# A change to a kernel

A Trainium2 kernel in raw Bass. Each change is traced through the code before it is run; then its result is given, and at the end why.

## The inputs

From the reference program:

~~~python
D_MODEL = 1024
BATCH = 1
SEQ = 256
DEPTH = 1
CTX_LEN = 256
GRID_W = 64
D_MIX = D_MODEL
RW_WIDTH = D_MIX // 2
RW_HEAD = 64
RW_HEADS = RW_WIDTH // RW_HEAD
DECAY_LORA = 64
AAA_LORA = 64
MLA_WIDTH = D_MIX - RW_WIDTH
MLA_HEADS = 8
QK_NOPE = 64
QK_ROPE = 32
QK_DIM = QK_NOPE + QK_ROPE
V_HEAD = MLA_WIDTH // MLA_HEADS
Q_LORA = 384
KV_LORA = 256
AXIS_DIM = QK_ROPE // 2
ROPE_THETA = 10000.0
Q_BLOCK = 128
NORM_EPS = 1e-6
LNX_EPS = 64e-5
ATTN_SCALE = QK_DIM ** -0.5
N_SHIFT = 3 * RW_WIDTH + 2 * DECAY_LORA + 2 * AAA_LORA
MLA_LAT = Q_LORA + KV_LORA + QK_ROPE
D_IN = N_SHIFT + RW_WIDTH + MLA_LAT + MLA_WIDTH
SPLITS = (N_SHIFT, N_SHIFT + RW_WIDTH, N_SHIFT + RW_WIDTH + MLA_LAT)
DEPTH_2 = 2
CHUNK = 64
N_META = 16
N_HEADS = 8
N_KV_HEADS = 2
HEAD_DIM = 128
KV_GROUP = N_HEADS // N_KV_HEADS
ATTN_WIDTH = N_HEADS * HEAD_DIM
IDX_HEADS = 8
IDX_DIM = 64
TOPK_MAX = 256
Q_BLOCK_2 = 64
RNN_WIDTH = D_MODEL
RNN_BLOCKS = 8
RNN_BLOCK_DIM = RNN_WIDTH // RNN_BLOCKS
def setup_inputs(seed=0):
    out = dict(first_inputs(seed))
    for name, value in second_inputs(seed + 1).items():
        if name != "x":
            out[name + "_2"] = value
    return out
def setup_inputs(seed=0):
    import zlib
    import numpy as np
    out = dict(_drawn_inputs(seed))
    spreads = {}
    factors = {'rw_w2': 7.85,
     'rw_a0': 3.393,
     'rw_kk': 3.256,
     'rw_ka': 3.158,
     'rw_lnx_g': 2.97,
     'rw_lnx_b': 4.525,
     'mla_q_norm_g': 8.0,
     'mla_kv_norm_g': 5.397,
     'mix_norm_g_2': 2.793,
     'q_norm_g_2': 8.0,
     'k_norm_g_2': 8.0,
     'rnn_ba_2': 8.0,
     'rnn_bx_2': 8.0,
     'conv_dw_b_2': 4.258,
     'conv_ln_g_2': 6.856,
     'conv_ln_b_2': 6.216,
     'ffn_norm_g_2': 4.344}
    for name, (base, spread) in spreads.items():
        noise = np.random.default_rng([zlib.crc32(name.encode()), seed]).standard_normal(out[name].shape)
        drawn = base * np.exp(spread * noise) if base else spread * noise
        out[name] = jnp.asarray(drawn.astype(out[name].dtype))
    for name, factor in factors.items():
        out[name] = (out[name] * factor).astype(out[name].dtype)
    return out
~~~

## The kernel

This version passes the check below. Parts that the changes do not touch are left out, as marked.

~~~python
from contextlib import ExitStack
import numpy as np
import concourse.bass as bass
from concourse import mybir
F32 = mybir.dt.float32
ALU = mybir.AluOpType
ACT = mybir.ActivationFunctionType
AX_X = mybir.AxisListType.X
P = 128
D = 1024
KD = D // P
TX = 256
T1 = 2 * TX
META = 16
T2 = TX + META
EPS = 1e-6
LNX_EPS = 64e-5
CH = 64
NCH = T1 // CH
MLA_SCALE = 96 ** -0.5
DECAY = float(np.exp(-0.5))
ATT_SCALE = P ** -0.5
IDX_SCALE = 512 ** -0.5
TOPK = 64
BIG = 1e30
TAKEN = -3e38
LAYERS = 2
FT = 22
# ... lines 29 to 36 stand in the diff
    0, 2, 3, 11, 15, 16, 17, 21, 25, 26, 38, 42, 46, 50, 54, 76, 87)
LSTREAM = [*range(3), *range(13, 21), *range(3, 13), *range(22, 26), 21, *range(26, 87)]
QI_M, KI_M, CV_M, Q_M, K_M, V_M, XR_M, YG_M, GA_M, GT_M, END_M = (
    0, 4, 5, 21, 29, 31, 33, 41, 49, 65, 89)
QT = [(0, META), (META, P), (META + P, P)]
KT = [(0, P), (P, P), (2 * P, T2 - 2 * P)]
KEYS = [META, META + P, T2]
SEEN = [(0, META), (META + 64, META + P), (META + 192, T2)]
def key_tiles(t):
    return [(at, min(n, KEYS[t] - at)) for at, n in KT if at < KEYS[t]]
CONST0 = [("ident", 128), ("ones", 128)]
CONST1 = [("blk", 128), ("perm32", 32), ("mcos", TX), ("msin", TX), ("mask", 256),
          ("lev", 384), ("restart", T1)]
CONST2 = [("perm128", 128), ("perm64", 128), ("cosa", T2), ("sina", T2), ("cosi", T2), ("sini", T2),
          ("adm", 3 * T2)]
PARAM1 = [("norm_g", 8), ("ada_b", 24), ("c", 16), ("mu", 28), ("w0", 8), ("a0", 8), ("kk", 4), ("ka", 4),
# ... lines 53 to 66 left out
def along(ap, n):
    return ap.unsqueeze(2).broadcast_to((ap.shape[0], ap.shape[1], n))
def build(nc, x_h, const0_h, const1_h, const2_h, param1_h, param2_h, meta_h, w1_h, w2_h, out_h):
    with ExitStack() as ctx:
        def sb(name, shape):
            return ctx.enter_context(nc.sbuf_tensor(name, shape, F32))
        def sem(name):
            return ctx.enter_context(nc.semaphore(name))
        PS = ctx.enter_context(nc.psum_tensor("PS", [P, 8, 512], F32))
        ring = sb("ring", [P, RING, SLOT])
# ... lines 77 to 81 left out
        smalls = sb("smalls", [P, 256])
# ... lines 83 to 89 left out
        def cut(base, *shape):
            n = int(np.prod(shape))
            assert base + n <= ARENA, (base, n)
            return shaped(arena[:, base:base + n], *shape)
        def small(base, *shape):
            n = int(np.prod(shape))
            assert base + n <= 256, (base, n)
            return shaped(smalls[:, base:base + n], *shape)
# ... lines 98 to 100 left out
        ident, ones = const(c0, CONST0, "ident"), const(c0, CONST0, "ones")
# ... lines 102 to 109 left out
        norm_g, ada_b = const(par, PARAM1, "norm_g"), const(par, PARAM1, "ada_b")
        c_in, mu = const(par, PARAM1, "c"), const(par, PARAM1, "mu", 2, 14)
        w0, a0 = const(par, PARAM1, "w0", 2, 4), const(par, PARAM1, "a0", 2, 4)
        kk_g, ka, rk = const(par, PARAM1, "kk"), const(par, PARAM1, "ka"), const(par, PARAM1, "rk")
        lnx_g, lnx_b = const(par, PARAM1, "lnx_g"), const(par, PARAM1, "lnx_b")
        mq_g, mkv_g, final_g = (const(par, PARAM1, n) for n in ("q_g", "kv_g", "final_g"))
        XT = cut(0, KD, T1)
        KK = XT[:, :, 0:TX]
        REST = cut(4096, 11, TX)
        KVL = cut(6912, 3, T1)
        HT = cut(24832, KD, T1)
        ROWS = cut(33024, 24 * P)
        SQ1 = cut(12544, KD, T1)
        RS1 = cut(8448, T1)
        SH = cut(8448, 14, T1)
        BON = cut(8448 + 12 * T1, 4, TX)
# ... lines 126 to 131 stand in the diff
        DT, GATES = cut(33024, 2, 4, 512), (cut(37120, 4, T1), cut(28928, 4, T1))
        WDIAG = cut(28928, 2, 4, P)
        TA, TB = (cut(33024 + i * 2048, 4, T1) for i in range(2))
        QM, KM, VM = cut(24832, 8, TX), cut(26880, 8, T1), cut(30976, 4, 512)
        PTM, PM, MT1 = cut(37120, 2, 4, TX), cut(10496, 4, 512), cut(10496, 3, 512)
        LSQ, LSK = cut(28928, 3, TX), cut(29696, 2, T1)
        lent = ring[:, :, :].rearrange("p a b -> p (a b)")
        def lend(i, *shape):
            return shaped(lent[:, 512 * i:512 * i + int(np.prod(shape))], *shape)
        VU = lend(0, NCH, 4, 2, CH)
        XL = [lend(at, 2, 4, CH) for at in range(8, 12)] + [cut(38144, 2, 4, CH)]
        ZW = lend(12, 2, 2, 2, 4, CH)
        AS, RH, P1 = cut(11520, 2, 4, CH), cut(12032, 2, 4, CH), cut(38656, 2, 2 * CH)
        BKN = cut(24832, 2, 2, 4, 128)
        MKA, MRB, MRK = cut(26880, 2, 2, 4, CH), cut(27904, 2, 2, 4, CH), cut(28928, 2, 2, 4, CH)
        ST, SP = cut(29952, 2, 2, 4, CH), cut(7424, 2, 4, CH)
# ... lines 148 to 154 stand in the diff
        adm = const(cst, CONST2, "adm", 3, T2)
        q2 = [{n: const(par2[:, l, :], PARAM2, n) for n, _ in PARAM2} for l in range(LAYERS)]
        conv_w = [const(par2[:, l, :], PARAM2, "conv_w", KD, 4) for l in range(LAYERS)]
        dw_w = [const(par2[:, l, :], PARAM2, "dw_w", KD, 31) for l in range(LAYERS)]
        NT = cut(0, KD, T2)
        AT = cut(0, KD, T2)
        QIb = cut(2176, 4, T2)
        KIb = cut(3264, T2)
        Qb = cut(3536, KD, T2)
        Kb = cut(5712, 2, T2)
        Vb = cut(6256, 3, 256)
        XR = cut(7024, KD, T2 + 3)
        YG = cut(9224, KD, T2)
        CVA = cut(11400, KD, T2 + 30)
        CVG = cut(13816, KD, T2)
        GT = cut(15992, 24, T2)
# ... lines 171 to 179 left out
        GH = U4
        DEC = cut(7024, KD, T2)
        RSF, MIX, COSR, SINR, SQS, SQF = (RS2[:, i, :] for i in range(1, 7))
        MG = RG
        MTB = IG
        SG = cut(22520, 2, T2)
        KSW = SG[:, 0, :]
        WI, M8 = small(0, 2, 8), small(16, 8)
        WT, VR = TQ[64:72, 3, :], SB[:, 0:2, :]
        NM, SM, RSM = small(24, 4), small(28, 4), small(32, 4)
        CF, NCF, L1, L2, L3, L4 = (small(40 + 8 * i, 8) for i in range(6))
        EPSB = small(96, 1)
        CSQ = cut(11400, KD, T2)
        CSUM = TQ[:, 1:3, :]
        consts_in, consts1_in, params_in, x_in = (
            sem("consts_in"), sem("consts1_in"), sem("params_in"), sem("x_in"))
# ... lines 196 to 204 stand in the diff
        mq_made, mq_kept, mk_made, mk_kept, mv_made, mv_kept = (
            sem("mq_made"), sem("mq_kept"), sem("mk_made"), sem("mk_kept"), sem("mv_made"), sem("mv_kept"))
        swap_made, roped = sem("swap_made"), sem("roped")
        ms_made, ms_max, ms_exp, mp_ready, mpt_made, mpt_kept, mo_made, mo_kept = (
            sem("ms_made"), sem("ms_max"), sem("ms_exp"), sem("mp_ready"), sem("mpt_made"),
            sem("mpt_kept"), sem("mo_made"), sem("mo_kept"))
        shifted, tanh_ready, bias_ready, lora_made, lora_kept = (
            sem("shifted"), sem("tanh_ready"), sem("bias_ready"), sem("lora_made"), sem("lora_kept"))
        dir_ready, gates_scaled = sem("dir_ready"), sem("gates_scaled")
        kk_sq, kk_sums, kk_var, kk_root = sem("kk_sq"), sem("kk_sums"), sem("kk_var"), sem("kk_root")
        pool_keys = sem("pool_keys")
        keys_ready, bon_in, bon_sums = sem("keys_ready"), sem("bon_in"), sem("bon_sums")
        steps_over, vt_made, vt_kept = sem("steps_over"), sem("vt_made"), sem("vt_kept")
        zeroed = [sem(f"zeroed{i}") for i in range(66)]
        SCAN_COUNTS = dict(
            a_made=NCH, a_kept=NCH, first_masked=NCH, first_ready=NCH, b_made=NCH, b_kept=NCH, t_made=NCH, t_kept=NCH, xl_ready=5 * NCH, z_ready=4 * NCH,
# ... lines 221 to 225 left out
        pn_in, pn_mean, pn_sq, pn_var, pn_root, rw_ready = (
            sem("pn_in"), sem("pn_mean"), sem("pn_sq"), sem("pn_var"), sem("pn_root"), sem("rw_ready"))
        x1_made, x1_kept = sem("x1_made"), sem("x1_kept")
        fn_sq, fn_sums, fn_root = sem("fn_sq"), sem("fn_sums"), sem("fn_root")
        def weights(n, *shape):
            return shaped(ring[:, n % RING, 0:int(np.prod(shape))], *shape)
        def slot_wait(pe, n):
            pe.wait_ge(slot_in[n % RING], 16 * (n // RING + 1))
        def halves(h):
            return slice(64 * h, 64 * h + 64)
# ... lines 236 to 242 left out
        for i in range(14):
            WIN_TILES.append((P, T1, USH[:, i % 4, :], ACT.Copy))
        for i in range(4):
            WIN_TILES.append((P, TX, REST[:, i, :], ACT.Silu))
        for i in range(3):
            WIN_TILES.append((P, TX, REST[:, 4 + i, :], ACT.Copy))
        for i in range(2):
            WIN_TILES.append((P, T1, KVL[:, i, :], ACT.Copy))
        WIN_TILES.append((32, T1, KVL[64:96, 2, :], ACT.Copy))
        for i in range(4):
            WIN_TILES.append((P, TX, REST[:, 7 + i, :], ACT.Silu))
        def keep_mla(act, j):
# ... lines 255 to 258 left out
            nc.scalar.activation(PTM[:, h % 2, :, P * t:P * t + P],
                                 PS[:, 6 + j % 2, :].rearrange("p (s q) -> p s q", s=4),
                                 ACT.Copy).then_inc(mpt_kept, 1)
# ... lines 262 to 279 left out
        consts2_in, params2_in, fm_ready, fn_added, mix_in, h_made = (
            sem("consts2_in"), sem("params2_in"), sem("fm_ready"), sem("fn_added"), sem("mix_in"), sem("h_made"))
        out_in = sem("out_in")
# ... lines 283 to 286 left out
            prob=6, pt_made=6, pt_kept=6, o_made=8, o_kept=8, conv_sum_in=1, conv_sum=1, conv_cent=1, conv_sq=1, conv_sq_in=1,
            conv_sq_sum=1, conv_root=1, conv_normed=1, conv_out=1, br_made=32, br_kept=32, merged=1, gate_made=FT,
            gate_kept=FT, up_made=FT, up_kept=FT, down_used=FT // 2, down_made=KD, h_added=KD)
        L = dict(zip(LAYER_COUNTS, zeroed))
        BASE = [{name: l * n + (SPENT[i] if i < len(SPENT) else 0) for i, (name, n) in enumerate(LAYER_COUNTS.items())}
                for l in range(LAYERS)]
        def slot_of(l, n):
            return R1 + l * N2 + n
        def lslot(l, n, *shape):
            return shaped(ring[:, slot_of(l, n) % RING, :], *shape)
        def lslot_wait(pe, l, n):
            pe.wait_ge(slot_in[slot_of(l, n) % RING], 16 * (slot_of(l, n) // RING + 1))
        def first_token(l):
            return META if l == LAYERS - 1 else 0
        def rounds(l):
            return [(t, g) for t in range(3) for g in range(2) if t or l < LAYERS - 1]
# ... lines 303 to 310 stand in the diff
                sp.wait_ge(x1_made, 2 * (n - WO1) + 2)
            else:
                l, i = divmod(n - R1, N2)
                B = BASE[l]
                for first, last, tile in ((QI_S, KW_S, QI_M), (CV_S, GA_S, CV_M), (GT_S, OR_S, GT_M)):
                    if first <= i < last:
                        sp.wait_ge(L["made"], B["made"] + tile + 2 * (i - first) + 2)
                for one, tile in ((KW_S, CV_M), (GA_S, GT_M)):
                    if i == one:
                        sp.wait_ge(L["made"], B["made"] + tile)
                if OR_S <= i < FF_S:
                    sp.wait_ge(L["br_made"], B["br_made"] + 2 * (i - OR_S) + 2)
                elif FF_S <= i < DN_S:
                    sp.wait_ge(L["up_made"], B["up_made"] + 2 * ((i - FF_S) // 2) + 2)
                elif i >= DN_S:
                    sp.wait_ge(L["down_used"], B["down_used"] + i - DN_S + 1)
        def sync_layers(sp):
            for n in range(R1, R1 + LAYERS * N2):
                slot_free(sp, n - RING)
                sp.dma_start(ring[:, n % RING, :], w2_h[(n - R1) // N2, LSTREAM[(n - R1) % N2]]).then_inc(slot_in[n % RING], 16)
            for f in range(0, KD, 2):
                sp.wait_ge(L["h_added"], BASE[LAYERS - 1]["h_added"] + f + 2)
                sp.dma_start(out_h[:, f:f + 2, :], H[:, f:f + 2, META:T2]).then_inc(out_in, 16)
            sp.wait_ge(out_in, 16 * KD // 2)
        def tensor_layers(pe, l):
            mm = nc.tensor.matmul
            B, NW = BASE[l], slice(0, T2)
            NQ = slice(first_token(l), T2)
            def sum_parts(src, bank, nw, done):
                mm(PS[:, bank, nw], ones, src[:, nw], start=True, stop=True).then_inc(done, 1)
            def norm_sums(nth, bank, nw):
                pe.wait_ge(L["added"], B["added"] + nth + 1)
                sum_parts(SQS, bank, nw, L["sums"])
# ... lines 344 to 355 left out
            for m in range(4):
# ... lines 357 to 364 left out
                if m == 0 and l == 0:
                    pe.wait_ge(fn_added, 1)
                    sum_parts(SQF, 4, slice(META, T2), fn_sums)
# ... lines 368 to 376 left out
            for i in range(8):
                if i == 1:
                    pe.wait_ge(L["kept"], B["kept"] + KI_M + 1)
                    for t in range(2):
                        last = nc.tensor.transpose(PS[:, 4, 8 * t:8 * t + 8], WT[:, META + P * t:META + P * t + P],
                                                   ident[64:72, 64:72])
                    last.then_inc(L["wi_made"], 1)
                if 2 <= i < 6:
                    t, g = divmod(i - 2, 2)
                    nk = slice(0, KEYS[t + 1])
# ... lines 387 to 403 left out
            for i in range(4):
                if i == 3:
                    pe.wait_ge(L["qk_read"], B["qk_read"] + 3)
                    pe.wait_ge(L["kept"], B["kept"] + V_M + 2)
                    for t, (at, n) in enumerate(KT):
                        for g in range(2):
                            last = nc.tensor.transpose(PS[0:n, 4 + t, P * g:P * g + P], VR[:, g, at:at + n], ident)
# ... lines 411 to 433 left out
            for r, (t, g) in enumerate(R):
# ... lines 435 to 443 left out
                for j in range(4):
                    for s, (at, n) in enumerate(key_tiles(t)):
                        last = nc.tensor.transpose(PS[0:n, 4 + j, P * s:P * s + rows], SB[0:rows, j, at:at + n],
                                                   ident[0:rows, 0:rows])
# ... lines 448 to 451 left out
            for g in range(2):
                if g:
                    pe.wait_ge(L["o_kept"], B["o_kept"] + 4)
                for j in range(4):
                    for s, (first, _) in enumerate(SEEN):
                        seen = slice(max(first, first_token(l)), T2)
# ... lines 458 to 526 left out
        def scalar_layers(act, l):
            a = nc.scalar.activation
            B, NW, q2l = BASE[l], slice(0, T2), q2[l]
            Q0 = first_token(l)
            NQ = slice(Q0, T2)
# ... lines 532 to 556 left out
            for i in range(4):
                keep(QI_M + i, QIb[:, i, NQ], ACT.Copy)
            def swap_halves(out, src, n):
                for lo in range(0, src.shape[0], 2 * n):
                    a(out[lo:lo + n], src[lo + n:lo + 2 * n], ACT.Copy, scale=-1.0)
                    last = a(out[lo + n:lo + 2 * n], src[lo:lo + n], ACT.Copy)
                return last
            act.wait_ge(L["made"], B["made"] + KI_M + 1)
            a(WT, PS[64:72, KI_M % 4, NW], ACT.Copy)
            for h in range(2):
                last = a(KIb[halves(h), :], PS[0:64, KI_M % 4, NW], ACT.Copy)
# ... lines 568 to 571 left out
            for i in range(8):
                if i == 1:
                    act.wait_ge(L["wi_made"], B["wi_made"] + 1)
                    a(WI.rearrange("p t h -> p (t h)"), PS[:, 4, 0:16], ACT.Copy).then_inc(L["wi_kept"], 1)
                if 2 <= i < 6:
                    nk = slice(0, KEYS[(i - 2) // 2 + 1])
# ... lines 578 to 581 left out
                for f in range(2):
                    m = CV_M + 2 * i + f
                    c = 2 * (i // 2) + f
                    if i % 2 == 0:
                        keep(m, CVA[:, c, 30:], ACT.Copy, nw=NW)
                    else:
                        keep(m, CVG[:, c, :], ACT.Sigmoid, nw=NW)
            for i in range(8):
                keep(Q_M + i, Qb[:, i, NQ], ACT.Copy)
            for i in range(2):
                keep(K_M + i, Kb[:, i, :], ACT.Copy, nw=NW)
# ... lines 593 to 596 left out
            for i in range(2):
                keep(V_M + i, VR[:, i, :], ACT.Copy, nw=NW)
            for i in range(8):
                if i == 7:
                    for t, (_, rows) in enumerate(KT):
                        act.wait_ge(L["v_turned"], B["v_turned"] + t + 1)
                        a(Vb[0:rows, t, :], PS[0:rows, 4 + t, 0:256], ACT.Copy).then_inc(L["v_kept"], 1)
                keep(XR_M + i, XR[:, i, 3:], ACT.Copy, nw=NW)
# ... lines 605 to 634 left out
            for r, (t, g) in enumerate(R):
# ... lines 636 to 647 left out
                for j in range(4):
                    h = 4 * g + j
                    whole = sum(n == P for _, n in key_tiles(t))
                    if whole:
                        last = a(PT[:, 0:whole, h, first:first + rows],
                                 PS[:, 4 + j, 0:P * whole].rearrange("p (s q) -> p s q", q=P), ACT.Copy)
                    for s, (_, n) in enumerate(key_tiles(t)):
                        if n < P:
                            last = a(PT[0:n, s, h, first:first + rows], PS[0:n, 4 + j, P * s:P * s + rows], ACT.Copy)
# ... lines 657 to 666 left out
            for h in range(8):
                act.wait_ge(L["o_made"], B["o_made"] + h + 1)
                a(AT[:, h, NQ], PS[:, 4 + h % 4, NQ], ACT.Copy).then_inc(L["o_kept"], 1)
# ... lines 670 to 698 left out
        def vector_layers(dve, l):
# ... lines 700 to 702 left out
            B, NW, q2l = BASE[l], slice(0, T2), q2[l]
            Q0 = first_token(l)
            NQ = slice(Q0, T2)
# ... lines 706 to 788 left out
            for i in range(4):
                t, g = divmod(i, 2)
                nk = slice(0, KEYS[t + 1])
# ... lines 792 to 858 left out
            for r, (t, g) in enumerate(R):
# ... lines 860 to 874 left out
                tt(s, s, along(RSM[0:rows], nk), ALU.mult).then_inc(L["prob"], 1)
                conv_work(min(at + 2, to), to)
                if len(R) == 6:
                    if r == 1:
                        rnn_inputs()
                    elif r in (2, 3):
                        rnn_scan(4 * (r - 2), 4 * (r - 1))
                elif r == 0:
                    rnn_inputs()
                elif r in (1, 2):
# ... lines 885 to 887 left out
        def vector_branches(dve, l):
# ... lines 889 to 892 left out
            NQ = slice(first_token(l), T2)
            for i in range(32):
# ... lines 895 to 909 left out
                elif b < 3:
# ... lines 911 to 939 left out
        def heads(c):
            return slice(CH * c, CH * c + CH)
        def scan_values(pe):
            for n in range(NCH):
                for c in range(4):
                    for h in range(2):
                        last = nc.tensor.matmul(PS[halves(1 - h), 4 + n // 2, 256 * (n % 2) + CH * c:256 * (n % 2) + CH * c + CH],
                                                SH[halves(h), 8 + c, CH * n:CH * n + CH], ident[halves(h), halves(h)],
# ... lines 948 to 959 left out
        def chunk_exps(act, n, d, bank):
            S = SCAN[d]
            act.wait_ge(S["sums_made"], n + 1)
            sums = PS[:, bank, :].rearrange("p (c s t) -> p c s t", c=4, s=2)
            nc.scalar.activation(PC[:, d, :, chunk_at(d, n)], sums[:, :, 1, CH - 1 if d == 0 else 0], ACT.Exp, scale=-DECAY)
            nc.scalar.activation(AR[n % 3][:, d].rearrange("p c s t -> p (c s t)"), PS[:, bank, :], ACT.Exp, scale=-DECAY)
# ... lines 966 to 976 left out
        def tensor_scan(pe):
            mm = nc.tensor.matmul
            each = [(q, h) for q in range(4) for h in range(2)]
            def first_products(n, d):
# ... lines 981 to 985 left out
                elif n:
# ... lines 987 to 1003 left out
            def turn(n, d):
# ... lines 1005 to 1010 left out
                for q in range(4):
                    last = nc.tensor.transpose(PS[:, 4 * d + 2, P * q:P * q + P],
                                               BKF[:, d, q, c, :, :].rearrange("p s t -> p (s t)"), ident)
# ... lines 1014 to 1162 left out
        def scalar_scan(act):
            a = nc.scalar.activation
            def q4(bank):
                return bank.rearrange("p (q x) -> p q x", q=4)
            def keep_first(n, d):
# ... lines 1168 to 1171 left out
                a(AS[:, d], q4(PS[:, 4 * d + 2, 0:256]), ACT.Copy).then_inc(S["a_kept"], 1)
            def keep_product(n, l, d):
                S = SCAN[d]
                act.wait_ge(S["p_made"], 5 * n + l)
                a(P1[:, d], PS[:, 4 * d, 0:128], ACT.Copy).then_inc(S["p_kept"], 1)
            def keep_right_side(m, d):
                S = SCAN[d]
                act.wait_ge(S["rh_made"] if m else S["v_made"], m if m else 1)
                a(RH[:, d], q4(PS[:, 4 * d + 3, 0:256]), ACT.Copy).then_inc(S["rh_kept"], 1)
            def keep_solved(m, d):
                S = SCAN[d]
                act.wait_ge(S["u_made"], m + 1)
                for h in range(2):
                    last = a(VU[halves(h), chunk_at(d, m), :, h, :], q4(PS[halves(h), 4 * d + 2, 0:256]), ACT.Copy)
                last.then_inc(S["u_kept"], 1)
            def keep_turned(n, d):
# ... lines 1188 to 1191 left out
                a(BKN[:, n % 2, d], q4(PS[:, 4 * d + 2, :]), ACT.Copy).then_inc(S["t_kept"], 1)
            for d in range(2):
                keep_first(0, d)
            for n in range(NCH + 1):
                m = n - 1
                for l in range(1, 6):
# ... lines 1198 to 1216 left out
                    if l == 5 and m >= 4:
                        for d in range(2):
                            S, c = SCAN[d], chunk_at(d, m)
                            act.wait_ge(S["y_made"], m - 3)
                            a(YF[:, d, :, heads(c - 4)], q4(PS[:, 4 * d + 1, 256:512]), ACT.Copy).then_inc(S["y_kept"], 1)
        def pool_scan(pool):
# ... lines 1223 to 1230 left out
            for n in range(NCH):
                m = n - 1
                for l in range(1, 6):
# ... lines 1234 to 1240 left out
                    if l == 2 and 1 <= m < NCH - 1:
                        for d in range(2):
                            S, c = SCAN[d], chunk_at(d, m)
                            pool.wait_ge(S["s_kept"], m)
                            tt(SP[:, d], ST[:, m % 2, d], along(PC[:, d, :, c], CH), ALU.mult).then_inc(S["sp_ready"], 1)
# ... lines 1246 to 1248 left out
        def vector_scan(dve):
            v = nc.vector
            tt, dr = v.tensor_tensor, v.drain
            def q4(bank):
                return bank.rearrange("p (q x) -> p q x", q=4)
            def part(bank, n, s):
                return q4(bank[:, 0:512 if n >= 4 else 256])[:, :, CH * s:CH * s + CH]
# ... lines 1256 to 1339 left out
                        first_turned(n + 1, l - 3)
                    if l == 5 and n < NCH - 1:
                        for d in range(2):
                            key_products(n + 1, d)
        block = ctx.enter_context(nc.Block())
        @block.sync
        def _(sp):
            sp.dma_start(par[:, 0:total(PARAM1)], param1_h).then_inc(params_in, 16)
            sp.dma_start(c0[:, :], const0_h).then_inc(consts_in, 16)
            for n in range(R1):
                if n >= RING:
                    slot_free(sp, n - RING)
                if n == WO1:
                    sp.wait_ge(steps_over, 4)
                sp.dma_start(ring[:, n % RING, :], w1_h[STREAM[n]]).then_inc(slot_in[n % RING], 16)
                if n == WIN + 1:
# ... lines 1356 to 1362 stand in the diff
                        sp.dma_start(par2[:, l, :], param2_h[l]).then_inc(params2_in, 16)
            sp.wait_ge(pn_var, 1)
            sp.dma_start(cst[:, 0:total(CONST2)], const2_h).then_inc(consts2_in, 16)
            sync_layers(sp)
        @block.tensor
        def _(pe):
            mm = nc.tensor.matmul
            pe.wait_ge(consts_in, 16)
            def decay_products(d):
                for t in range(4):
                    mm(PS[:, 4 + t, :], SH[halves(d), 12, P * t:P * t + P], low[halves(d), 0:512],
                       start=True, stop=False)
                    last = mm(PS[:, 4 + t, :], ones, WDIAG[:, d].rearrange("p c i -> p (c i)"),
                              start=False, stop=True)
                last.then_inc(lora_made, 1)
            def gate_products(d):
                for c in range(4):
# ... lines 1380 to 1408 stand in the diff
                    pe.wait_ge(tanh_ready, 1)
                    pe.wait_ge(bias_ready, 1)
                    decay_products(0)
                if i == 4:
                    pe.wait_ge(lora_kept, 1)
                    decay_products(1)
                if i == 6:
                    pe.wait_ge(lora_kept, 2)
                    pe.wait_ge(shifted, 2)
                    gate_products(0)
                if i == 8:
                    pe.wait_ge(lora_kept, 3)
                    gate_products(1)
                if i == 10:
                    pe.wait_ge(consts1_in, 16)
# ... lines 1424 to 1433 left out
                    for k in range(2):
                        last = mm(PS[:, 5, :], ones, LSK[:, k, :], start=k == 0, stop=k == 1)
                    last.then_inc(lat_sums, 1)
                    last = mm(PS[64:96, 6, 0:TX], perm32[64:96, :], KVL[64:96, 2, TX:T1], start=True, stop=True)
                    last.then_inc(swap_made, 1)
                slot_wait(pe, n)
                for f in range(2):
                    rows, width, dst, _ = WIN_TILES[m - WIN]
                    pe.wait_ge(tile_kept, m - 3)
                    lo = T1 - width
                    out = PS[:, m % 4, 0:width] if rows == P else PS[64:96, m % 4, 0:width]
                    for k in range(KD):
                        if m == WIN:
                            pe.wait_ge(h_ready, k + 1)
                        last = mm(out, weights(n, KD, 256)[:, k, P * f:P * f + rows], HT[:, k, lo:T1],
# ... lines 1449 to 1454 stand in the diff
            slot_wait(pe, UQ + 1)
            for h in range(8):
                if h >= 4:
                    pe.wait_ge(mq_kept, h - 3)
                for k in range(3):
                    w = weights(UQ + h // 4, 3, 384)
                    last = mm(PS[0:96, h % 4, 0:TX], w[:, k, 96 * (h % 4):96 * (h % 4) + 96], REST[:, 4 + k, :],
# ... lines 1462 to 1467 stand in the diff
            last.then_inc(swap_made, 1)
            slot_wait(pe, UKV)
            w = weights(UKV, 2, 1024)
            for h in range(0, 8, 2):
                if h >= 4:
                    pe.wait_ge(mk_kept, h - 2)
                for k in range(2):
                    for j in range(2):
                        last = mm(PS[halves(j), (h + j) % 4, :], w[:, k, 128 * (h + j):128 * (h + j) + 64], KVL[:, k, :],
                                  start=k == 0, stop=k == 1)
                        if k == 1:
                            last.then_inc(mk_made, 1)
            wv = w.rearrange("p k (h t n) -> p k h t n", h=8, t=2)
            for t in range(4):
                pe.wait_ge(mk_kept, t + 5)
# ... lines 1483 to 1490 left out
            for i in range(19):
                if i < 16:
# ... lines 1493 to 1495 left out
                    elif i >= 2:
# ... lines 1497 to 1499 left out
                if i >= 3:
# ... lines 1501 to 1504 left out
                    for s in range(4):
                        last = nc.tensor.transpose(PS[:, 6 + j % 2, P * s:P * s + P],
                                                   PM[:, j % 4, P * s:P * s + P], ident)
# ... lines 1508 to 1527 left out
            def wo_part(i, ks):
                for k in ks:
                    rhs = REST[:, k, :] if k < 4 else REST[:, 7 + k - 4, :]
                    last = mm(PS[:, i % 4, 0:TX], weights(WO1 + i // 2, KD, 256)[:, k, P * (i % 2):P * (i % 2) + P],
                              rhs, start=k == 4, stop=k == 3)
                return last
            for i in range(4):
                if i % 2 == 0:
                    slot_wait(pe, WO1 + i // 2)
                wo_part(i, range(4, 8))
            pe.wait_ge(rw_ready, 1)
            for i in range(8):
                if i >= 4:
                    if i % 2 == 0:
                        slot_wait(pe, WO1 + i // 2)
                    pe.wait_ge(x1_kept, i - 3)
                    wo_part(i, range(4, 8))
                wo_part(i, range(4)).then_inc(x1_made, 1)
            for l in range(LAYERS):
                tensor_layers(pe, l)
        @block.scalar
        def _(act):
            a = nc.scalar.activation
            def inverse_root(out, sums, n, e, done):
                a(out, sums, ACT.Ln, bias=EPSN[:, e:e + 1], scale=1.0 / n)
                nc.scalar.drain()
                last = a(out, out, ACT.Exp, scale=-0.5)
                if done is not None:
# ... lines 1556 to 1568 stand in the diff
                act.wait_ge(lora_made, d + 1)
                for t in range(4):
                    last = a(DT[:, d, t, :], PS[:, 4 + t, :], ACT.Sigmoid)
                last.then_inc(lora_kept, 1)
            def keep_gates(d):
                act.wait_ge(lora_made, d + 3)
                for c in range(4):
                    last = a(GATES[d][:, c, :], PS[:, 4 + c, :], ACT.Sigmoid, bias=a0[:, d, c:c + 1])
                last.then_inc(lora_kept, 1)
            def scale_gates(d):
                act.wait_ge(pool_keys, d + 1)
                for c in range(4):
                    last = a(GATES[d][:, c, :], GATES[d][:, c, :], ACT.Identity, bias=KA1[:, c:c + 1], scale=ka[:, c:c + 1])
                last.then_inc(gates_scaled, 1)
            for i, (rows, width, dst, func) in enumerate(WIN_TILES):
                m = WIN + i
                act.wait_ge(tile_made, m + 1)
# ... lines 1586 to 1588 left out
                a(dst, src, func).then_inc(tile_kept, 1)
# ... lines 1590 to 1598 left out
                if i == 7:
                    keep_gates(1)
                if i == 10:
                    act.wait_ge(kk_var, 1)
                    a(KSS, KSS, ACT.Ln)
                    nc.scalar.drain()
                    a(KSS, KSS, ACT.Exp, scale=-0.5).then_inc(kk_root, 1)
                if i in (13, 15):
                    scale_gates((i - 13) // 2)
                if i == 23:
                    act.wait_ge(keys_ready, 2)
                    nc.scalar.drain()
                    a(LSQ, REST[:, 4:7, :], ACT.Square)
                    a(LSK, KVL[:, 0:2, :], ACT.Square).then_inc(lat_sq, 1)
                if i == 25:
                    act.wait_ge(lat_sums, 1)
# ... lines 1615 to 1620 stand in the diff
            for h in range(8):
                act.wait_ge(mk_made, h + 1)
                a(KM[0:64, h, :], PS[halves(h % 2), h % 4, :], ACT.Copy).then_inc(mk_kept, 1)
            for t in range(4):
                act.wait_ge(mv_made, t + 1)
                a(VM[:, t, :], PS[:, t, :], ACT.Copy).then_inc(mv_kept, 1)
            for i in range(NCH // 2):
                act.wait_ge(vt_made, i + 1)
                for h in range(2):
                    o = halves(1 - h)
                    last = a(VU[o, 2 * i:2 * i + 2, :, h, :].rearrange("p n c i -> p (n c) i"),
                             PS[o, 4 + i, :].rearrange("p (m i) -> p m i", i=CH), ACT.Copy)
                last.then_inc(vt_kept, 1)
            for d in range(2):
                chunk_exps(act, 0, d, d)
            for i in range(18):
# ... lines 1637 to 1658 left out
        def _(pool):
# ... lines 1660 to 1665 left out
            g.tensor_tensor(eye, ident[:, 0:CH], ident[:, CH:P], ALU.add)
# ... lines 1667 to 1680 left out
                g.tensor_tensor(KDS[o].rearrange("p c (n t) -> p c n t", t=CH), BKF[o, 0, :, 4:8, 1 - h, :],
                                BKF[o, 1, :, 4:8, 1 - h, :], ALU.add)
            g.drain()
            g.tensor_tensor(KDS, KDS, SH[:, 0:4, TX:T1], ALU.mult)
            g.drain()
            g.tensor_tensor(KDS, KDS, along(rk, TX), ALU.mult)
            g.drain().then_inc(bon_in, 1)
            pool_scan(pool)
            pool.drain().then_inc(steps_over, 1)
        @block.vector
        def _(dve):
            v = nc.vector
            tt, ts, stt = v.tensor_tensor, v.tensor_scalar, v.scalar_tensor_tensor
            dr = v.drain
            v.memset(EPSN[:, 0:1], EPS)
            v.memset(EPSN[:, 1:2], LNX_EPS)
# ... lines 1697 to 1704 stand in the diff
            last.then_inc(bias_ready, 1)
            rs = RS1
# ... lines 1707 to 1713 stand in the diff
            tt(G1, G1, along(norm_g, 2), ALU.mult)
            dr()
            for k in range(KD):
                for c, lo in ((1, 0), (0, TX)):
                    last = ts(HT[:, k, lo:lo + TX], SQ1[:, k, lo:lo + TX], G1[:, k, c:c + 1], MOD[:, k, c:c + 1],
                              ALU.mult, ALU.add)
                dve.drain().then_inc(h_ready, 1)
            tt(C0, mu[:, 0, :], mu[:, 1, :], ALU.add)
            dr()
            ts(C0, C0, -1.0, 1.0, ALU.mult, ALU.add)
            ts(KA1, ka, -1.0, 1.0, ALU.mult, ALU.add)
            dr()
            for j, i in enumerate(SHIFT_ORDER):
                dve.wait_ge(tile_kept, WIN + j + 1)
                u = USH[:, j % 4, :]
                ts(SH[:, i, :], u, C0[:, i:i + 1], None, ALU.mult)
                for e in range(2):
                    dr()
                    to = SH[:, i, :].rearrange("p (b t) -> p b t", b=2)[:, :, 1 - e:TX - e]
                    of = u.rearrange("p (b t) -> p b t", b=2)[:, :, e:TX - 1 + e]
                    last = stt(to, of, mu[:, e, i:i + 1], to, ALU.mult, ALU.add)
                last.then_inc(shifted, 1)
                if j == 5:
                    dr()
                    for c in range(4):
                        ts(KSC[:, c, :], SH[:, 4 + c, :], kk_g[:, c:c + 1], None, ALU.mult)
                    dr()
                    tt(KSS, KSC, KSC, ALU.mult).then_inc(kk_sq, 1)
                if j == 10:
                    dve.wait_ge(kk_sums, 1)
                    ts(KSS, PS[:, 4:8, :], 1e-24, None, ALU.max).then_inc(kk_var, 1)
# ... lines 1745 to 1750 stand in the diff
                    o = halves(h)
                    last = tt(slots_of(BKF[o, d], 1 - h), by_chunk(GATES[d][o]), by_chunk(SH[o, 4:8, :]), ALU.mult)
                last.then_inc(keys_ready, 1)
            r = slice(64, 96)
            dve.wait_ge(swap_made, 1)
            tt(MT1[r, 2, 0:TX], PS[r, 6, 0:TX], msin[r], ALU.mult)
            tt(KVL[r, 2, TX:T1], KVL[r, 2, TX:T1], mcos[r], ALU.mult)
            dr()
            tt(KVL[r, 2, TX:T1], KVL[r, 2, TX:T1], MT1[r, 2, 0:TX], ALU.add)
            dve.wait_ge(lat_root, 1)
            for k in range(3):
                stt(REST[:, 4 + k, :], REST[:, 4 + k, :], mq_g[:, k:k + 1], MT1[:, 0, 0:TX], ALU.mult, ALU.mult)
            for k in range(2):
# ... lines 1764 to 1769 stand in the diff
            for i in range(4):
                q, part = QM[r, 2 * i:2 * i + 2, :], MT1[r, i % 2, :].rearrange("p (h t) -> p h t", h=2)
                tt(part, PS[r, 4 + i, :].rearrange("p (h t) -> p h t", h=2), over(msin[r], 2), ALU.mult)
                tt(q, q, over(mcos[r], 2), ALU.mult)
                dr()
                last = tt(q, q, part, ALU.add)
            last.then_inc(roped, 1)
            for i in range(17):
                if i < 16:
                    dve.wait_ge(ms_made, i + 1)
                    v.reduce_max(MNEG[:, i:i + 1], PS[:, 2 + i % 4, :], AX_X)
                    dr()
                    ts(MNEG[:, i:i + 1], MNEG[:, i:i + 1], -MLA_SCALE, None, ALU.mult).then_inc(ms_max, 1)
                if i >= 1:
                    j = i - 1
                    dve.wait_ge(ms_exp, j + 1)
# ... lines 1786 to 1821 left out
            tt(GH[:, :, 0:META], H[:, :, 0:META], along(q2[0]["mix_g"], META), ALU.mult).then_inc(fm_ready, 1)
            for i in range(8):
                dve.wait_ge(x1_made, i + 1)
                stt(XT[:, i, TX:T1], PS[:, i % 4, 0:TX], MOD[:, 16 + i, 0:1], XT[:, i, TX:T1],
# ... lines 1826 to 1828 left out
def layout_constants():
# ... lines 1830 to 1838 left out
    t = {"ident": np.eye(P), "ones": np.ones((P, P))}
# ... lines 1840 to 1874 left out
def layout_first(v):
    par = {"norm_g": columns(v["norm_g"]), "ada_b": columns(v["ada_b"]),
# ... lines 1877 to 1935 left out
~~~

## The check

Each version is built for the chip and then run in the instruction-level simulator with its race detector on. The run must end, and the outputs must be finite and agree with the reference within bounds. A version can fail by a data race, a semaphore race, a deadlock, NaN or inf, wrong values, a read of memory that it has not written, or a refusal by the build. The simulator fills memory that was never written with NaN and refuses most reads of bytes that still belong to an earlier tile. The race detector takes semaphore waits and drains, with what follows from them, as order. Queue order serves between TensorE's matmuls and transposes, except in the row-tile case below; on another engine it does not order a compute instruction's write after an earlier compute instruction's read, whatever the distance. It also counts as data races, when nothing orders them, two engines on one PSUM bank and 32-partition quadrant, reads included; two matmuls from different row tiles of one tiling mode into one bank and quadrant; and two Pool instructions in which different Q7 cores both read or both write the same 16 partitions, the cores being counted from each operand's start partition. A wait on an engine's compute instruction covers its earlier compute instructions. Most reads of SBUF or PSUM bytes last written under another tensor's name are refused, padding included.

## Change 1, to the kernel above

~~~diff
--- before.py
+++ after.py
@@ -29,8 +29,8 @@
 RING = 4
 SLOT = 2048
 ARENA = 39168
-ADA, WIN, UQ, UKV, WO1, R1 = 0, 12, 26, 28, 29, 33
-STREAM = [*range(12), 18, 14, 15, 12, 13, 16, 17, *range(19, 26), *range(27, 34)]
+ADA, WIN, GATE, UQ, UKV, WO1, R1 = 0, 8, 22, 26, 28, 29, 33
+STREAM = [*range(8), 18, 14, 15, 12, 13, 16, 17, *range(19, 26), *range(8, 12), *range(27, 34)]
 LORA, N1 = 26, 34
 SHIFT_ORDER = (12, 13, 4, 5, 6, 7, 0, 1, 2, 3, 8, 9, 10, 11)
 (QI_S, KW_S, CV_S, Q_S, K_S, V_S, XR_S, YG_S, GA_S, GT_S, OR_S, OA_S, OC_S, WO_S, FF_S, DN_S, N2) = (
@@ -126,6 +126,7 @@
         KDS = cut(15616, 4, TX)
         BKF = cut(16640, 2, 4, NCH, 2, CH)
         low = cut(23808, 1024)
+        SCW, ROWSG = cut(32768, KD, 32), cut(30976, KD * P)
         KSS, KSC = cut(16640, 4, T1), cut(18688, 4, T1)
         YF = cut(30976, 2, 4, TX)
         USH = cut(30976, 4, T1)
@@ -148,7 +149,7 @@
         AR, EX = [cut(at, 2, 4, 2, CH) for at in (14592, 37120, 10496)], cut(7936, 2, 4, CH)
         SC, MOD, G1 = small(0, KD, 2), small(16, 24, 2), small(64, KD, 2)
         C0, KA1, PC = small(80, 14), small(96, 4), small(100, 2, 4, NCH)
-        EPSN = small(252, 2)
+        EPSN, SEL = small(252, 2), small(176, 2)
         FM = small(168, KD)
         MNEG, MSUM, MRS = small(204, 16), small(220, 16), small(236, 16)
         cosa, sina, cosi, sini = (const(cst, CONST2, n) for n in ("cosa", "sina", "cosi", "sini"))
@@ -196,9 +197,10 @@
         slot_in = [sem(f"slot_in{i}") for i in range(RING)]
         tile_made, tile_kept = sem("tile_made"), sem("tile_kept")
         lora_in = sem("lora_in")
-        c_sig, c_silu = sem("c_sig"), sem("c_silu")
+        c_sig = sem("c_sig")
         sq_ready, sums_ready, root_ready, mod_made = (
             sem("sq_ready"), sem("sums_ready"), sem("root_ready"), sem("mod_made"))
+        c_spread, gate_rows, gate_added = sem("c_spread"), sem("gate_rows"), sem("gate_added")
         h_ready = sem("h_ready")
         lat_sq, lat_sums, lat_root, lat_normed = (
             sem("lat_sq"), sem("lat_sums"), sem("lat_root"), sem("lat_normed"))
@@ -303,8 +305,10 @@
         def slot_free(sp, n):
             if n < WIN:
                 sp.wait_ge(tile_made, n + 1)
+            elif n < GATE:
+                sp.wait_ge(tile_made, WIN + 2 * (n - WIN) + 2)
             elif n < UQ:
-                sp.wait_ge(tile_made, WIN + 2 * (n - WIN) + 2)
+                sp.wait_ge(tile_made, n + 15)
             elif n < WO1:
                 sp.wait_ge(mv_made, 4)
             elif n < R1:
@@ -1356,7 +1360,7 @@
                     sp.dma_start(low, w1_h[LORA, :, 0:1024]).then_inc(lora_in, 16)
                 if n == 1:
                     sp.dma_start(XT, x_h).then_inc(x_in, 16)
-                if n == RING - 1:
+                if n == WIN + 1:
                     sp.dma_start(cst[:, 0:total(CONST1)], const1_h).then_inc(consts1_in, 16)
                     sp.dma_start(H[:, :, 0:META], meta_h).then_inc(consts2_in, 16)
                     for l in range(LAYERS):
@@ -1380,29 +1384,30 @@
                     last = mm(PS[:, 4 + c, :], low[halves(d), 512 + P * c:512 + P * c + P],
                               SH[halves(d), 13, :], start=True, stop=True)
                 last.then_inc(lora_made, 1)
-            pe.wait_ge(c_silu, 1)
+            def mod_rows(n, bank):
+                for k in range(KD):
+                    o = slice(32 * (k % 4), 32 * (k % 4) + 32)
+                    last = mm(PS[o, bank, 0:256], SCW[:, k, :], weights(n, KD, 256)[:, k, :], start=k < 4, stop=k >= 4)
+                last.then_inc(tile_made, 1)
+            pe.wait_ge(c_spread, 2)
             for n in range(ADA, WIN + 1):
                 if n < WIN:
                     slot_wait(pe, n)
                     if n >= 4:
                         pe.wait_ge(tile_kept, n - 3)
-                    for k in range(KD):
-                        last = mm(PS[0:2, n % 4, 0:256], SC[:, k, :], weights(n, KD, 256)[:, k, :],
-                                  start=k == 0, stop=k == KD - 1)
-                    last.then_inc(tile_made, 1)
+                    mod_rows(n, n % 4)
                 if n >= 1:
                     pe.wait_ge(tile_kept, n)
                     for m in (2 * n - 2, 2 * n - 1):
-                        last = nc.tensor.transpose(PS[:, 5, 2 * m:2 * m + 2], ROWS[0:2, P * m:P * m + P],
-                                                   ident[0:2, 0:2])
-                if n == 5:
+                        last = mm(PS[:, 5, 2 * m:2 * m + 2], ROWS[:, P * m:P * m + P], SEL, start=True, stop=True)
+                if n == 3:
                     pe.wait_ge(sq_ready, 1)
                     for k in range(KD):
                         mm_k = mm(PS[:, 4, :], ones, SQ1[:, k, :], start=k == 0, stop=k == KD - 1)
                     mm_k.then_inc(sums_ready, 1)
             last.then_inc(mod_made, 1)
             m = WIN
-            for n in range(WIN, UQ):
+            for n in range(WIN, GATE):
                 i = m - WIN
                 if i == 2:
                     pe.wait_ge(lora_in, 16)
@@ -1449,6 +1454,17 @@
                                   start=k == 0, stop=k == KD - 1)
                     last.then_inc(tile_made, 1)
                     m += 1
+            pe.wait_ge(c_spread, 3)
+            for n in range(GATE, UQ):
+                slot_wait(pe, n)
+                pe.wait_ge(tile_kept, m - 3)
+                mod_rows(n, m % 4)
+                m += 1
+            for i in range(KD):
+                if i % 2 == 0:
+                    pe.wait_ge(tile_kept, m - 3 + i // 2)
+                last = mm(PS[:, 7, 2 * i:2 * i + 2], ROWSG[:, P * i:P * i + P], SEL, start=True, stop=True)
+            last.then_inc(gate_rows, 1)
             pe.wait_ge(lat_normed, 1)
             pe.wait_ge(tile_kept, m)
             slot_wait(pe, UQ)
@@ -1462,6 +1478,7 @@
                               start=k == 0, stop=k == 2)
                 last.then_inc(mq_made, 1)
             pe.wait_ge(mq_kept, 8)
+            pe.wait_ge(gate_added, 1)
             for i in range(4):
                 last = mm(PS[64:96, 4 + i, :], perm32[64:96, :],
                           QM[64:96, 2 * i:2 * i + 2, :].rearrange("p h t -> p (h t)"), start=True, stop=True)
@@ -1556,13 +1573,13 @@
                     last.then_inc(done, 1)
             act.wait_ge(params_in, 16)
             a(SC[:, :, :], c_in.rearrange("p (k c) -> p k c", c=2), ACT.Sigmoid).then_inc(c_sig, 1)
-            for n in range(12):
+            for n in range(ADA, WIN):
                 act.wait_ge(tile_made, n + 1)
-                a(ROWS[0:2, 256 * n:256 * n + 256], PS[0:2, n % 4, 0:256], ACT.Copy).then_inc(tile_kept, 1)
-                if n == 3:
+                a(ROWS[:, 256 * n:256 * n + 256], PS[:, n % 4, 0:256], ACT.Copy).then_inc(tile_kept, 1)
+                if n == 1:
                     act.wait_ge(x_in, 16)
                     a(SQ1, XT, ACT.Square).then_inc(sq_ready, 1)
-                if n == 5:
+                if n == 3:
                     act.wait_ge(sums_ready, 1)
                     inverse_root(RS1, PS[:, 4, :], D, 0, root_ready)
             def keep_decays(d):
@@ -1615,6 +1632,10 @@
                     a(MT1[:, 0, 0:TX], PS[:, 4, 0:TX], ACT.Ln, bias=EPSN[:, 0:1], scale=1.0 / 384)
                     inverse_root(MT1[:, 1, :], PS[:, 5, :], 256, 0, None)
                     a(MT1[:, 0, 0:TX], MT1[:, 0, 0:TX], ACT.Exp, scale=-0.5).then_inc(lat_root, 1)
+            for i in range(4):
+                m = WIN + 28 + i
+                act.wait_ge(tile_made, m + 1)
+                a(ROWSG[:, 256 * i:256 * i + 256], PS[:, m % 4, 0:256], ACT.Copy).then_inc(tile_kept, 1)
             for h in range(8):
                 act.wait_ge(mq_made, h + 1)
                 a(QM[0:96, h, :], PS[0:96, h % 4, 0:TX], ACT.Copy).then_inc(mq_kept, 1)
@@ -1697,8 +1718,16 @@
             dr()
             dve.wait_ge(params_in, 16)
             dve.wait_ge(c_sig, 1)
-            tt(SC, SC, c_in.rearrange("p (k c) -> p k c", c=2), ALU.mult).then_inc(c_silu, 1)
+            tt(SC, SC, c_in.rearrange("p (k c) -> p k c", c=2), ALU.mult)
+            v.memset(SCW, 0.0)
+            dr()
+            v.tensor_copy(SCW[:, :, 0:2], SC).then_inc(c_spread, 1)
             dve.wait_ge(consts_in, 16)
+            tt(SEL, ident[:, 0:2], ident[:, 32:34], ALU.add)
+            for j in (2, 3):
+                dr()
+                last = tt(SEL, SEL, ident[:, 32 * j:32 * j + 2], ALU.add)
+            last.then_inc(c_spread, 1)
             for d in range(2):
                 for c in range(4):
                     last = ts(WDIAG[:, d, c, :], ident, w0[:, d, c:c + 1], None, ALU.mult)
@@ -1707,7 +1736,7 @@
             dve.wait_ge(root_ready, 1)
             tt(SQ1, XT, over(rs, KD), ALU.mult)
             dve.wait_ge(mod_made, 1)
-            tt(MOD, PS[:, 5, 0:48].rearrange("p (m c) -> p m c", c=2), along(ada_b, 2), ALU.add)
+            tt(MOD[:, 0:16, :], PS[:, 5, 0:32].rearrange("p (m c) -> p m c", c=2), along(ada_b[:, 0:16], 2), ALU.add)
             dr()
             ts(G1, MOD[:, 8:16, :], 1.0, None, ALU.add)
             dr()
@@ -1745,6 +1774,10 @@
                 if j == 11:
                     dve.wait_ge(kk_root, 1)
                     tt(KK, two(KSC), two(KSS), ALU.mult).then_inc(dir_ready, 1)
+            dr()
+            v.memset(SCW, 0.0)
+            dr()
+            v.tensor_copy(SCW[:, :, 0:2], SC).then_inc(c_spread, 1)
             for d in range(2):
                 dve.wait_ge(gates_scaled, d + 1)
                 for h in range(2):
@@ -1764,6 +1797,9 @@
                 last = stt(KVL[:, k, :], KVL[:, k, :], mkv_g[:, k:k + 1], MT1[:, 1, :], ALU.mult, ALU.mult)
             last.then_inc(lat_normed, 1)
             dr()
+            dve.wait_ge(gate_rows, 1)
+            tt(MOD[:, 16:24, :], PS[:, 7, 0:16].rearrange("p (m c) -> p m c", c=2), along(ada_b[:, 16:24], 2), ALU.add
+               ).then_inc(gate_added, 1)
             dve.wait_ge(mq_made, 1)
             v.tensor_copy(KM[r, :, :], over(KVL[r, 2, :], 8))
             dve.wait_ge(swap_made, 2)
~~~

### Trace

**Step 1. The diff in order.**
- Constants: WIN 12→8, new GATE=22; UQ, UKV, WO1 and R1 unchanged; STREAM moves rows 8..11 behind the 14 input slots.
- New arena views `SCW = cut(32768, KD, 32)` and `ROWSG = cut(30976, KD * P)`; new `SEL = small(176, 2)`.
- `c_silu` goes; `c_spread`, `gate_rows` and `gate_added` come.
- `slot_free` gains a GATE branch, `tile_made` n+15.
- The CONST1, meta and param2 loads move from n=3 to n=WIN+1.
- PE: `mod_rows` on four column tiles, SEL products in bank 5, gate rows in banks 0–3 and bank 7, and a wait on `gate_added`.
- Act: 8 ROWS copies of 128 partitions, squares at n==1, root at n==3, four ROWSG copies.
- DVE: builds SCW and SEL, splits MOD into 0:16 and 16:24, spreads SC a second time.

**Step 2. Stream and ring.** STREAM holds 8+7+7+4+7 = 33 = R1 entries. Index 22..25 gives rows 8..11, and 26 gives row 27, the same row that the old index 26 gave. WIN_TILES has 14+4+3+2+1+4 = 28 tiles, which is 14 slots, 8..21. `tile_made` reaches 8 after ADA, 36 after WIN and 40 after GATE.
`slot_free(21)` waits 8+26+2 = 36; `slot_free(22)` waits 37; `slot_free(25)` waits 40. Each equals the count of the last read of that slot.
Could the sync queue stall? Slot 25 needs `slot_free(21)` = 36, which precedes the gate phase. Slots 26, 27 and 28 need 37, 38 and 39. The `steps_over` wait comes only at n=29. Nothing circular.

**Step 3. Late loads.** At n=9 the queue waits on `slot_free(5)`, `tile_made` 6, then loads `low` and afterwards CONST1. PE wants `lora_in` at i=2 and `consts1_in` at i=10. Both loads are issued once tile 6 exists, which neither wait holds up. SEL takes ident from `c0`, a separate load with `consts_in`. Closed for the printed waits; the pool's opening lines are left out.

**Step 4. SCW and SEL, first build.** DVE: `tt(SC, ...)`, `v.memset(SCW, 0.0)`, `dr()`, then `v.tensor_copy(SCW[:, :, 0:2], SC).then_inc(c_spread, 1)`. The drain orders both earlier writes before the copy. SEL starts as columns 0:2 plus 32:34, after `dve.wait_ge(consts_in, 16)`; each later add follows a `dr()`. SEL[32j+c, c] = 1. PE's `wait_ge(c_spread, 2)` covers SCW, SEL and the earlier EPSN memsets, so Act's bias, read after `tile_made` and `sums_ready`, is ordered too.
SEL occupies 176..178: FM ends at 176 and MNEG starts at 204. No printed small overlaps.

**Step 5. `mod_rows` by hand.** k=0 writes PS[0:32], k=3 writes PS[96:128], all `start`; k=4 adds to 0:32 and k=7 to 96:128. Do the four open groups clear each other's bits? The PSUM page of the Trainium skill puts the zero region at one bank × the quadrants written, so k=1's start leaves quadrant 0 alone. M=32 fills all 32 rows of the quadrant, so all 128 rows are written before Act copies them.
Is base partition 96 legal? The TensorE page of the Trainium skill permits column tiles at 0/32/64/96. All use K=128, so one row tile; the rule on different row tiles does not bite.
Value: row 32q+c holds the sum over k=q and q+4, and rows with c≥2 are zero from SCW. ROWS.T @ SEL adds the four partial rows for c=0 and 1, the right modulation column.

**Step 6. ADA loop.** n=0: slot 0, bank 0. n=4: `tile_kept` 1 frees bank 0. n=8: only `tile_kept` 8, then m=14, 15 into bank 5 columns 28..31. Each SEL product clears bits, not the data of earlier columns.
n=3: PE waits `sq_ready`, which Act posts after `tile_made` 2; the `tile_kept` 3 wait follows the same Act queue, no cycle. Act at n==3 waits `sums_ready`, posted in PE's n=3. Act then reads bank 4 while PE writes bank 5 and banks 0–3: separate banks. MOD reads 0:32 of bank 5 after `mod_made`; G1 uses MOD 8:16 only, so the unwritten 16:24 is not read here.

**Step 7. Arena overlaps.** SCW is 32768..33024, the upper half of USH slot 3 (32512..33024). Act's first USH[3] write comes at i=3, after `tile_made` 12, so after PE's ADA reads. ROWS starts at 33024: adjacent, no overlap.
Second spread: is USH[3] still being read? Its last tile is j=11; Act's write is behind `tile_kept`, the DVE reads are closed by the `dr()` after the loop. SC at small 0..16 is untouched by printed code until the layers.
ROWSG is 30976..32000, USH slots 0 and 1, last read by DVE at j=12 and 13. Act writes it after `tile_made` 37, which follows PE's `wait_ge(c_spread, 3)`, which follows that drain. LSK ends at 30720 and GATES[1] at 30976, so neither reaches it. VM (30976..33024) is written after `mv_made`, which PE posts after reading SCW and ROWSG. Ordered.

**Step 8. Gate phase waits.** m=36 waits `tile_kept` 33, the keep of tile 32 in bank 0; m=39 waits 36. Act keeps `m = WIN + 28 + i` = 36..39 from the same banks. For i=0 PE waits 40−3 = 37, for i=6 it waits 40: each ROWSG pair is kept before its product.
Can this lock? DVE posts the third `c_spread` before `gates_scaled`, needing only tiles, `kk_sums` and `kk_root`. Act's wait on `keys_ready` 2 at i==23 lies behind that spread on DVE, and the spread needs nothing from i≥23. PE posts `gate_rows` before waiting on `lat_normed`; DVE posts `lat_normed` before waiting on `gate_rows`. No cycle.

**Step 9. Bank 7.** Its earlier printed DVE reader is `ts(KSS, PS[:, 4:8, :], ...)` at j=10, covered by `c_spread` 3. Act's lora reads precede later tile keeps on its queue, and PE has waited on `tile_kept` 37. The DVE read of gate rows is closed before PE's rope products by `pe.wait_ge(gate_added, 1)`. UQ tiles use banks 0–3 after `tile_kept` 40.
MOD 16:24 is next read by DVE in the `x1_made` loop, with many drains between. The DVE add has one PSUM input and one SBUF input: legal.

**Step 10. Weighing.** No fault was found in the printed lines. The riskiest access is the reuse of USH as ROWSG and SCW, closed by the `dr()` before the second spread and `pe.wait_ge(c_spread, 3)`. Remaining doubt lies in left-out pool lines and in the builder's handling of four column tiles in one bank. The forecast is a pass.

Verdict before the run: it passes the check (chance of passing: 82 in 100).

### Result

The version passed the check. It also gave the right result on a Trainium2 chip.

## Why change 1 passed

A near version failed with a data race:

~~~text
RaceCondition: Single-core race (core 0)
READ(smalls) without proper synchronization with prior op WRITE(smalls) which is DVE instruction #8, but this READ is only synchronized with DVE instructions through #5.
Prior Instruction I-9956 : DVE TensorTensor out=[dt.float32@smalls_set+176:[[256, 128], [1, 2]]] in=[dt.float32@smalls_set+176:[[256, 128], [1, 2]], dt.float32@c0_set+96:[[256, 128], [1, 2]]] op=AluOpType.add 
[cut]
~~~

From that version to this one:

~~~diff
--- before.py
+++ after.py
@@ -1390,5 +1390,5 @@
                     last = mm(PS[o, bank, 0:256], SCW[:, k, :], weights(n, KD, 256)[:, k, :], start=k < 4, stop=k >= 4)
                 last.then_inc(tile_made, 1)
-            pe.wait_ge(c_spread, 1)
+            pe.wait_ge(c_spread, 2)
             for n in range(ADA, WIN + 1):
                 if n < WIN:
@@ -1455,5 +1455,5 @@
                     last.then_inc(tile_made, 1)
                     m += 1
-            pe.wait_ge(c_spread, 2)
+            pe.wait_ge(c_spread, 3)
             for n in range(GATE, UQ):
                 slot_wait(pe, n)
@@ -1727,5 +1727,6 @@
             for j in (2, 3):
                 dr()
-                tt(SEL, SEL, ident[:, 32 * j:32 * j + 2], ALU.add)
+                last = tt(SEL, SEL, ident[:, 32 * j:32 * j + 2], ALU.add)
+            last.then_inc(c_spread, 1)
             for d in range(2):
                 for c in range(4):
~~~

The easiest place to break is `SEL`, which DVE builds in three adds after it has already posted `c_spread` for `SCW`. PE reads `SEL` at n=1 in `mm(PS[:, 5, 2 * m:2 * m + 2], ROWS[:, P * m:P * m + P], SEL, ...)`. The wait on `tile_kept` does not help: no printed Act wait before that point follows the `SEL` adds.

What holds it is `last.then_inc(c_spread, 1)` on the last add, together with `pe.wait_ge(c_spread, 2)`. A wait on an engine's compute instruction covers its earlier compute instructions, so count 2 covers `SCW` and all three adds.

The near version put no increment on the adds, and PE waited for `c_spread` 1. Its message fits: the write is a DVE add into smalls+176 from c0+96, which is the j=3 add, DVE instruction #8. By the printed lines #5 is likely the `tensor_copy` into `SCW` (two `EPSN` memsets, `tt(SC, ...)`, memset, copy; drains not counted). The message as printed, which is cut, does not name the reader; it is likely the PE product with `SEL`.

The second spread thereby becomes the third increment, so the gate phase waits for 3. A wait left at 2 there would no longer cover the rebuilt `SCW` (not run).

The deciding rule, that one engine's read of what another engine wrote needs a wait reaching the write, comes from the check's text and the message.

The trace in hindsight. Step 4 decided it: it counted `c_spread` 2 as covering "SCW, SEL and the earlier EPSN memsets", the very edge whose absence failed the near version. Step 7 then used count 3 for the second spread, which recounts correctly: copy, last `SEL` add, second copy.



Step 10 ranked the `USH` reuse as riskiest; the near run instead shows the `SEL` edge failing. Step 3 left the pool's opening lines open, and step 10 the builder's handling of four column tiles in one bank. The pass settles both for build and simulator, and the right result on the chip was reported separately.

To carry over. When a change adds a second operand built after the producer has already posted its semaphore, check that an increment sits on that operand's last write or on a later compute instruction or drain of that engine, and that the reader waits for that count, itself or through another engine's waits. Then recount every later wait on the same semaphore.
